# Program-order scheduling of the tensor engine across the main projection and attention loop

A Trainium2 kernel in Tile, reviewed for correctness before it was run.

## The reference

~~~python
import math
import jax
import jax.numpy as jnp
from jax import lax
import numpy as np
D_MODEL = 1024
BATCH = 1
SEQ = 2048
DEPTH = 1
DEC_BATCH = 8
DEC_SEQ = 16
PAST_LEN = 512
CHUNK = 64
Q_BLOCK = 128
N_HEADS_A = 4
HEAD_DIM_A = 64
WIDTH_A = N_HEADS_A * 2 * HEAD_DIM_A
N_HEADS_B = 8
HEAD_DIM_B = 64
WIDTH_B = N_HEADS_B * HEAD_DIM_B
IN_WIDTH = 4 * WIDTH_A + 4 * WIDTH_B + 2 * D_MODEL
ROPE_THETA = 10000.0
NORM_EPS = 1e-6
kernel_name = 'streaming_diff_stickbreak_hybrid'
def rms_norm(x, g):
    xf = x.astype(jnp.float32)
    y = xf * lax.rsqrt(jnp.mean(xf * xf, axis=-1, keepdims=True) + NORM_EPS)
    return (y * g.astype(jnp.float32)).astype(x.dtype)
def rope(x, pos):
    half = x.shape[-1] // 2
    inv = ROPE_THETA ** (-jnp.arange(half, dtype=jnp.float32) / half)
    ang = pos.astype(jnp.float32)[:, None] * inv[None, :]
    cos = jnp.cos(ang)[None, :, None, None, :]
    sin = jnp.sin(ang)[None, :, None, None, :]
    xf = x.astype(jnp.float32)
    x1, x2 = xf[..., :half], xf[..., half:]
    return jnp.concatenate([x1 * cos - x2 * sin, x2 * cos + x1 * sin], axis=-1).astype(x.dtype)
def adaln_modulate(x, c, norm_g, w_ada, b_ada):
    mod = c @ w_ada + b_ada
    shift, scale, gate = jnp.split(mod, 3, axis=-1)
    h = rms_norm(x, norm_g) * (1.0 + scale[:, None, :]) + shift[:, None, :]
    return h, gate[:, None, :]
def project_inputs(h, w_in, pos):
    b, s, _ = h.shape
    sizes = [WIDTH_A] * 4 + [WIDTH_B] * 4 + [D_MODEL] * 2
    idx = [int(i) for i in np.cumsum(sizes)[:-1]]
    qa, ka, va, za, qb, kb, vb, zb, ga, gb = jnp.split(h @ w_in, idx, axis=-1)
    qa = rope(qa.reshape(b, s, N_HEADS_A, 2, HEAD_DIM_A), pos)
    ka = rope(ka.reshape(b, s, N_HEADS_A, 2, HEAD_DIM_A), pos)
    va = va.reshape(b, s, N_HEADS_A, 2 * HEAD_DIM_A)
    qb = qb.reshape(b, s, N_HEADS_B, HEAD_DIM_B)
    kb = kb.reshape(b, s, N_HEADS_B, HEAD_DIM_B)
    vb = vb.reshape(b, s, N_HEADS_B, HEAD_DIM_B)
    return qa, ka, va, za, qb, kb, vb, zb, ga, gb
def diff_lambda(lq1, lk1, lq2, lk2, lam_init):
    f32 = jnp.float32
    return (jnp.exp(jnp.sum(lq1.astype(f32) * lk1.astype(f32)))
            - jnp.exp(jnp.sum(lq2.astype(f32) * lk2.astype(f32))) + lam_init)
def diff_attention(q, k, v, qpos, kpos, lam):
    s = jnp.einsum('bqhcd,bkhcd->bhcqk', q, k,
                   preferred_element_type=jnp.float32) * (HEAD_DIM_A ** -0.5)
    mask = (kpos // CHUNK)[None, :] <= (qpos // CHUNK)[:, None]
    p = jax.nn.softmax(jnp.where(mask, s, -jnp.inf), axis=-1)
    w = p[:, :, 0] - lam * p[:, :, 1]
    o = jnp.einsum('bhqk,bkhe->bqhe', w, v, preferred_element_type=jnp.float32)
    return o.astype(v.dtype)
def stick_breaking_attention(q, k, v, qpos, kpos):
    z = jnp.einsum('bqhd,bkhd->bhqk', q, k,
                   preferred_element_type=jnp.float32) * (HEAD_DIM_B ** -0.5)
    mask = kpos[None, :] < qpos[:, None]
    log_1m = jnp.where(mask, jax.nn.log_sigmoid(-z), 0.0)
    log_a = jax.nn.log_sigmoid(z) + lax.cumsum(log_1m, axis=3, reverse=True) - log_1m
    a = jnp.where(mask, jnp.exp(log_a), 0.0)
    o = jnp.einsum('bhqk,bkhd->bqhd', a, v, preferred_element_type=jnp.float32)
    return o.astype(v.dtype)
def merge_branches(oa, ob, za, zb, ga, gb, subln_g, lam_init, w_branch_a, w_branch_b, w_out):
    b, s = oa.shape[:2]
    oa = rms_norm(oa, subln_g) * (1.0 - lam_init)
    ya = (oa.reshape(b, s, WIDTH_A) * jax.nn.silu(za)) @ w_branch_a
    yb = (ob.reshape(b, s, WIDTH_B) * jax.nn.silu(zb)) @ w_branch_b
    return (jax.nn.sigmoid(ga) * ya + jax.nn.sigmoid(gb) * yb) @ w_out
def setup_inputs(seed: int = 0) -> dict:
    key = jax.random.key(seed)
    ks = jax.random.split(key, 24)
    f32 = jnp.float32
    nrm = lambda k, shape, s=1.0: (jax.random.normal(k, shape, f32) * s)
    return {
        'x_prompt': nrm(ks[0], (BATCH, SEQ, D_MODEL)),
        'x_sample': nrm(ks[1], (DEC_BATCH, DEC_SEQ, D_MODEL)),
        'c_prompt': nrm(ks[2], (BATCH, D_MODEL)),
        'c_sample': nrm(ks[3], (DEC_BATCH, D_MODEL)),
        'cache_a_k': nrm(ks[4], (DEPTH, DEC_BATCH, PAST_LEN, N_HEADS_A, 2, HEAD_DIM_A)),
        'cache_a_v': nrm(ks[5], (DEPTH, DEC_BATCH, PAST_LEN, N_HEADS_A, 2 * HEAD_DIM_A)),
        'cache_b_k': nrm(ks[6], (DEPTH, DEC_BATCH, PAST_LEN, N_HEADS_B, HEAD_DIM_B)),
        'cache_b_v': nrm(ks[7], (DEPTH, DEC_BATCH, PAST_LEN, N_HEADS_B, HEAD_DIM_B)),
        'norm_g': 1.0 + nrm(ks[8], (DEPTH, D_MODEL), 0.1),
        'w_ada': nrm(ks[9], (DEPTH, D_MODEL, 3 * D_MODEL), 0.5 * D_MODEL ** -0.5),
        'b_ada': nrm(ks[10], (DEPTH, 3 * D_MODEL), 0.02),
        'w_in': nrm(ks[11], (DEPTH, D_MODEL, IN_WIDTH), D_MODEL ** -0.5),
        'lambda_q1': nrm(ks[12], (DEPTH, HEAD_DIM_A), 0.1),
        'lambda_k1': nrm(ks[13], (DEPTH, HEAD_DIM_A), 0.1),
        'lambda_q2': nrm(ks[14], (DEPTH, HEAD_DIM_A), 0.1),
        'lambda_k2': nrm(ks[15], (DEPTH, HEAD_DIM_A), 0.1),
        'subln_g': 1.0 + nrm(ks[16], (DEPTH, 2 * HEAD_DIM_A), 0.1),
        'w_branch_a': nrm(ks[17], (DEPTH, WIDTH_A, D_MODEL), WIDTH_A ** -0.5),
        'w_branch_b': nrm(ks[18], (DEPTH, WIDTH_B, D_MODEL), WIDTH_B ** -0.5),
        'w_out': nrm(ks[19], (DEPTH, D_MODEL, D_MODEL), D_MODEL ** -0.5),
        'final_g': 1.0 + nrm(ks[20], (D_MODEL,), 0.1),
    }
def reference(x_prompt, x_sample, c_prompt, c_sample, cache_a_k, cache_a_v, cache_b_k, cache_b_v,
              norm_g, w_ada, b_ada, w_in, lambda_q1, lambda_k1, lambda_q2, lambda_k2, subln_g,
              w_branch_a, w_branch_b, w_out, final_g):
    bp, sp, _ = x_prompt.shape
    ns = x_sample.shape[1]
    past = cache_a_k.shape[2]
    pos_p = jnp.arange(sp, dtype=jnp.int32)
    pos_s = past + jnp.arange(ns, dtype=jnp.int32)
    kpos_s = jnp.arange(past + ns, dtype=jnp.int32)
    n_blocks = sp // Q_BLOCK
    xp, xs = x_prompt, x_sample
    pak, pav, pbk, pbv = [], [], [], []
    sak, sav, sbk, sbv = [], [], [], []
    for l in range(DEPTH):
        lam_init = 0.8 - 0.6 * math.exp(-0.3 * l)
        lam = diff_lambda(lambda_q1[l], lambda_k1[l], lambda_q2[l], lambda_k2[l], lam_init)
        h, gate = adaln_modulate(xp, c_prompt, norm_g[l], w_ada[l], b_ada[l])
        qa, ka, va, za, qb, kb, vb, zb, ga, gb = project_inputs(h, w_in[l], pos_p)
        def block(i):
            start = i * Q_BLOCK
            qpos = start + jnp.arange(Q_BLOCK, dtype=jnp.int32)
            oa_blk = diff_attention(lax.dynamic_slice_in_dim(qa, start, Q_BLOCK, axis=1),
                                    ka, va, qpos, pos_p, lam)
            ob_blk = stick_breaking_attention(lax.dynamic_slice_in_dim(qb, start, Q_BLOCK, axis=1),
                                              kb, vb, qpos, pos_p)
            return oa_blk, ob_blk
        oa, ob = lax.map(block, jnp.arange(n_blocks, dtype=jnp.int32))
        oa = jnp.moveaxis(oa, 0, 1).reshape(bp, sp, N_HEADS_A, 2 * HEAD_DIM_A)
        ob = jnp.moveaxis(ob, 0, 1).reshape(bp, sp, N_HEADS_B, HEAD_DIM_B)
        xp = xp + gate * merge_branches(oa, ob, za, zb, ga, gb, subln_g[l], lam_init,
                                        w_branch_a[l], w_branch_b[l], w_out[l])
        pak.append(ka)
        pav.append(va)
        pbk.append(kb)
        pbv.append(vb)
        h, gate = adaln_modulate(xs, c_sample, norm_g[l], w_ada[l], b_ada[l])
        qa, ka, va, za, qb, kb, vb, zb, ga, gb = project_inputs(h, w_in[l], pos_s)
        oa = diff_attention(qa, jnp.concatenate([cache_a_k[l], ka], axis=1),
                            jnp.concatenate([cache_a_v[l], va], axis=1), pos_s, kpos_s, lam)
        ob = stick_breaking_attention(qb, jnp.concatenate([cache_b_k[l], kb], axis=1),
                                      jnp.concatenate([cache_b_v[l], vb], axis=1), pos_s, kpos_s)
        xs = xs + gate * merge_branches(oa, ob, za, zb, ga, gb, subln_g[l], lam_init,
                                        w_branch_a[l], w_branch_b[l], w_out[l])
        sak.append(ka)
        sav.append(va)
        sbk.append(kb)
        sbv.append(vb)
    y_prompt = rms_norm(xp, final_g)
    y_sample = rms_norm(xs, final_g)
    return (y_prompt, y_sample,
            jnp.stack(pak), jnp.stack(pav), jnp.stack(pbk), jnp.stack(pbv),
            jnp.stack(sak), jnp.stack(sav), jnp.stack(sbk), jnp.stack(sbv))
_drawn_inputs = setup_inputs
def setup_inputs(seed=0):
    import zlib
    import numpy as np
    out = dict(_drawn_inputs(seed))
    spreads = {}
    factors = {'lambda_q1': 4.805,
     'lambda_q2': 200.0,
     'lambda_k2': 3.5,
     'subln_g': 3.066,
     'cache_b_k': 2.897}
    for name, (base, spread) in spreads.items():
        noise = np.random.default_rng([zlib.crc32(name.encode()), seed]).standard_normal(out[name].shape)
        drawn = base * np.exp(spread * noise) if base else spread * noise
        out[name] = jnp.asarray(drawn.astype(out[name].dtype))
    for name, factor in factors.items():
        out[name] = (out[name] * factor).astype(out[name].dtype)
    return out
~~~

## The kernel before

This version passed the check below.

Parts that the change does not touch are left out, as marked.

~~~python
import math
from contextlib import ExitStack
import numpy as np
import concourse.bass as bass
import concourse.tile as tile
from concourse import mybir
from concourse._compat import with_exitstack
F32 = mybir.dt.float32
F16 = mybir.dt.float16
BF16 = mybir.dt.bfloat16
I32 = mybir.dt.int32
AF = mybir.ActivationFunctionType
ALU = mybir.AluOpType
AX = mybir.AxisListType
NOSYNC = mybir.DependencyInfo(mybir.DependencyClass.NoSync, mybir.DependencyReason.DATA)
P = 128
D = 1024
KT = D // P
SEQ = 2048
NB = 8
NS = 16
PAST = 512
NT = SEQ // P
GROUPS = [(0, 512), (512, 512), (1024, 512), (1536, 512), (2048, 128)]
EPS = 1e-6
LAM_INIT = 0.8 - 0.6 * math.exp(-0.3 * 0)
NEG = -3.0e38
STICK = 14
SEG = 8
PV_LAG = 30.0
PIECE, CHUNK, PV_A, PV_B = 0.44, 0.22, 0.17, 0.085
WT_BUFS = 5
SC_BUFS = 6
W_READY = 9
WIDE_BUFS = 6
P0_AT = 2.0, 4.0, 6.0
K_BUFS = 6
V_BUFS = 23
S_TILES = 13
S_PERIOD = 6
S_LONG = 10
H_AT = 2
Q_BUFS = 6
TR_AFTER = 5
LEAD = 5.0
TILE_TIME = 0.6
SAMPLE_TIME = 0.3
GATES = [(u // 2 * 512, u % 2 * 512) for u in range(8)]
C_ROPE = 0
C_ID = C_ROPE + 17 * 96
C_MA = C_ID + 128
C_MB = C_MA + 64
C_MAS = C_MB + 128
C_MBS = C_MAS + 128
C_SEL = C_MBS + 128
C_PAR = C_SEL + 256
C_N = C_PAR + 2
def shape_constants():
    half = 32
    inv = (10000.0 ** (-np.arange(half, dtype=np.float64) / half)).astype(np.float32)
    pos = np.concatenate([np.arange(SEQ), np.tile(PAST + np.arange(NS), NB)]).astype(np.float32)
# ... lines 62 to 77 left out
    return c
def interleaved(*streams):
    order = []
    for i, pieces in enumerate(streams):
# ... lines 82 to 91 left out
def layer_kernel(ctx: ExitStack, tc: tile.TileContext, a: dict):
    nc = tc.nc
    V, S, G, T = nc.vector, nc.scalar, nc.gpsimd, nc.tensor
    load = nc.sync.dma_start
    last_table = [None]
    def act(**kw):
        i = S.activation(**kw)
        if last_table[0] is not None:
            tc.add_manual_dep(i.ins, last_table[0].ins.name, NOSYNC, reason="table order")
# ... lines 101 to 138 left out
    dram = ctx.enter_context(tc.tile_pool(name="dram", bufs=1, space=bass.MemoryType.DRAM))
    hT_d = [dram.tile([P, w // P, 2, KT, P], F16, name=f"hT_d{g}") for g, (_, w) in enumerate(GROUPS)]
    o_d = [dram.tile([P, D], F32, name=f"o_d{t}") for t in range(NT + 1)]
    z_d = [dram.tile([P, D], F32, name=f"z_d{t}") for t in range(NT + 1)]
    g_d = [dram.tile([P, 2 * D], F32, name=f"g_d{t}") for t in range(NT + 1)]
    s_d = [dram.tile([P, 8, P], F16, name=f"s_d{u}") for u in range(8)]
    gate_d = dram.tile([9, D], F32, name="gate_d")
    keys_d = {(n, h, i): dram.tile([P, 16, P], F16, name=f"keys_{n}{h}{i}") for n in ("ak", "bk") for h in range(4) for i in range(4)}
    con = ctx.enter_context(tc.tile_pool(name="con", bufs=1))
    ps = ctx.enter_context(tc.tile_pool(name="ps", bufs=2, space=bass.MemoryType.PSUM))
    tiny = ctx.enter_context(tc.tile_pool(name="tiny", bufs=6))
    unit = ctx.enter_context(tc.tile_pool(name="unit", bufs=2))
    c01 = ctx.enter_context(ExitStack())
    def buffers_of_4k(name, n):
        pool = ctx.enter_context(tc.tile_pool(name=name, bufs=1, side="right", reuse_waits="tile"))
        return [pool.tile([P, 1024], F32, name=f"{name}{i}") for i in range(n)]
    free = buffers_of_4k("wa", 8)
    hs = buffers_of_4k("hs", 3)
    kvp = c01.enter_context(tc.tile_pool(name="kvp", bufs=2))
    stg = c01.enter_context(tc.tile_pool(name="stg", bufs=2))
    BANKS = {"mm": 2, "s": 3, "t": 1, "o": 2}
    def bank(tag, dt=F32):
        return ps.tile([P, 512 if dt == F32 else 1024], dt, tag=tag, name=f"ps_{tag}", bufs=BANKS[tag])
    ident = con.tile([P, P], F32, name="ident")
    load(out=ident, in_=a["shapes"][:, C_ID : C_ID + P])
    sel = con.tile([16, P], F32, name="sel")
    id16 = con.tile([P, P], F16, name="id16")
    V.tensor_copy(out=id16, in_=ident)
    idb = con.tile([P, P], BF16, name="idb")
    V.tensor_copy(out=idb, in_=ident)
    masks = con.tile([P, C_SEL - C_MA], BF16, name="masks")
# ... lines 170 to 173 left out
    ones = con.tile([P, P], F32, name="ones")
    V.memset(ones, 1.0)
    zero_t = con.tile([P, 1], F32, name="zero_t")
# ... lines 177 to 181 left out
    def scales(square, pool, name, n=1):
        tag = "sc" if n == 1 else f"sc{n}"
        kw = {} if n == 1 else dict(bufs=1)
        q = tiny.tile([P, n], F32, tag=tag + "_q", name="sc_q", **kw)
        V.tensor_scalar(out=q, in0=square, scalar1=2.0 ** -46, scalar2=None, op0=ALU.max)
        f = tiny.tile([P, n], I32, tag=tag + "_f", name="sc_f", **kw)
        V.tensor_scalar(out=f, in0=q.bitcast(I32), scalar1=24, scalar2=None, op0=ALU.logical_shift_right)
        e = tiny.tile([P, 2 * n], I32, tag=tag + "_e", name="sc_e", **kw)
        V.tensor_scalar(out=e[:, 0:n], in0=f, scalar1=-1.0, scalar2=204.0, op0=ALU.mult, op1=ALU.add)
        V.tensor_scalar(out=e[:, n : 2 * n], in0=f, scalar1=50.0, scalar2=None, op0=ALU.add)
        s = pool.tile([P, 2 * n], I32, tag=name, name=name)
        V.tensor_scalar(out=s, in0=e, scalar1=23, scalar2=None, op0=ALU.logical_shift_left)
        return s.bitcast(F32)
    def rsqrt(sums, n, width, pool, name):
        m, tag = (4, "rs") if n <= 4 else (n, f"rs{n}")
        kw = {} if n <= 4 else dict(bufs=1)
        q = tiny.tile([P, m], F32, tag=tag + "_q", name="rs_q", **kw)[:, 0:n]
        V.tensor_scalar(out=q, in0=sums, scalar1=1.0 / width, scalar2=EPS, op0=ALU.mult, op1=ALU.add)
        i = tiny.tile([P, m], I32, tag=tag + "_i", name="rs_i", **kw)[:, 0:n]
        V.tensor_scalar(out=i, in0=q.bitcast(I32), scalar1=1, scalar2=None, op0=ALU.logical_shift_right)
        y = pool.tile([P, m], I32, tag=name, name=name)[:, 0:n]
        V.tensor_scalar(out=y, in0=i, scalar1=-1.0, scalar2=1597463007.0, op0=ALU.mult, op1=ALU.add)
        y = y.bitcast(F32)
        t = tiny.tile([P, m], F32, tag=tag + "_t", name="rs_t", **kw)[:, 0:n]
# ... lines 206 to 211 left out
    def rsqrt_one(sums, width, pool, name):
        c = tiny.tile([P, 4], F32, tag="r1", name="r1")
# ... lines 214 to 217 left out
        y = pool.tile([P, 1], I32, tag=name, name=name)
# ... lines 219 to 228 left out
    def sum_squares(src, n, dst, width=1024, scale=1.0):
        for i in range(0, n, width):
            junk = tiny.tile([P, width], F16, tag="junk", name="junk", bufs=1)
# ... lines 232 to 234 left out
    def add_up(acc, n):
        if n == 1:
            return acc[:, 0:1]
        col = tiny.tile([P, 1], F32, tag="col", name="col")
        V.tensor_reduce(out=col, in_=acc[:, 0:n], axis=AX.X, op=ALU.add)
        return col
    def add_up_all(acc):
        col = tiny.tile([P, acc.shape[1]], F32, tag="cols", name="cols", bufs=1)
# ... lines 243 to 252 left out
    lam = con.tile([P, 1], F32, name="lam")
    ls_i = con.tile([P, 2], I32, name="ls_i")
    ls = ls_i.bitcast(F32)
    nlam = con.tile([P, 1], F32, name="nlam")
    g8 = con.tile([P, 1], F32, name="g8")
    nh2 = con.tile([P, 1], F32, name="nh2")
    sh_box = []
    units = [None] * 8
    def prepare_unit(u, keep=None):
        h, kind = u // 2, u % 2
        U = dict(h=h, kind=kind, u=u, w=[], wg=[], bufs=[])
# ... lines 264 to 275 left out
        def norm(name, k, i):
            if k == 0:
                U[name + "acc"] = unit.tile([P, 4], F32, tag=name + "acc", name=name + "acc")
# ... lines 279 to 286 left out
        def bounds():
            fsq = total(add_up(U["wacc"], 4))
            U["sw"] = scales(fsq, unit, "sw")
            U["fsq"] = unit.tile([P, 1], F32, tag="fsq", name="fsq")
# ... lines 291 to 314 left out
    def finish_unit(u):
        U = units[u]
        sw, sh = U["sw"], sh_box[0]
        sc = con.tile([P, 7], F32, name=f"usc{u}")
# ... lines 319 to 331 left out
    wsums = con.tile([P, 16], F32, name="wsums")
    cexp = con.tile([P, 8, 4], I32, name="cexp")
    csums = con.tile([P, 8, 4], F32, name="csums")
    osums = con.tile([P, NT + 1, 4], F32, name="osums")
    qs = c01.enter_context(tc.tile_pool(name="qs", bufs=1))
    qbuf = [qs.tile([P, 2, 2, 2, 64], F16, name=f"qbuf{i}") for i in range(2)]
# ... lines 338 to 345 left out
    def project(U, t):
# ... lines 347 to 349 left out
        def start():
# ... lines 351 to 357 left out
            if kind == 0:
                box["r"] = stg.tile([P, 96], F32, tag="rope", name="rope")
# ... lines 360 to 371 left out
        def finish():
            p, s2, s = box["p"], sc[:, 2:3], sq[:, 0:1]
            pr = stg.tile([P, 512], F32, tag="pr", name="pr", bufs=3)
# ... lines 375 to 378 left out
            else:
                S.activation(out=pr[:, P:384], in_=p[:, P:384], func=AF.Identity, scale=sc[:, 1:2])
                assert t % len(rings) not in silu_z
                silu_z[t % len(rings)] = rings[t % len(rings)]
                S.activation(out=rings[t % len(rings)], in_=p[:, 384:512], func=AF.Identity, scale=sc[:, 1:2])
            qb = qbuf[t % len(qbuf)]
            k16 = stg.tile([P, 2, 2, 64], F16, tag="k16", name="k16")
            vt = kvp.tile([P, 2, 2, 64], F16, tag="v", name="v", bufs=V_BUFS)
# ... lines 387 to 393 left out
            if kind == 0:
                cosT, sinT = box["r"][:, 0:32], box["r"][:, 32:96]
                x4 = pr[:, 0:256].rearrange("p (c f d) -> p c f d", c=4, f=2)
                rot = stg.tile([P, 256], F32, tag="rot", name="rot")
                r2 = stg.tile([P, 256], F32, tag="r2", name="r2", bufs=1)
# ... lines 399 to 436 left out
    def transpose_qk(U, t):
        g, i = t // 4, t % 4
        q16, k16 = U.pop(("q16", t)), U.pop(("k16", t))
        pt = bank("t", F16)
        for c in range(2):
# ... lines 442 to 446 left out
        if t == NT:
            sam = stg.tile([P, 6, P], F16, tag="sam", name="sam", bufs=1)
            qst, kst = sam[:, 0:4, :], sam[:, 4:6, :]
        else:
            if i == 0:
                U["k"][g] = kvp.tile([P, 2, 512], F16, tag="k", name="k", bufs=K_BUFS)
            U["q", t] = qst = stg.tile([P, 4, P], F16, tag="qst", name="qst", bufs=Q_BUFS)
# ... lines 454 to 459 left out
    def new_job(U, t, c, nb, pool=None):
        segs = [(0, nb)] if t == NT else [(lo, min(lo + SEG, nb)) for lo in range(0, nb, SEG)]
        return dict(U=U, t=t, c=c, pool=pool, segs=[dict(lo=lo, hi=hi) for lo, hi in segs])
    def buffers(job, seg):
        if "p" not in seg:
            for x in "pn":
                if job["t"] == NT:
                    seg[x] = job["pool"].tile([P, 5 * P], F32, tag="dsc", name="dsc", bufs=4)
                else:
                    seg[x] = scp.tile([P, SEG * P + 4], F32, tag=x, name="sc_" + x, bufs=SC_BUFS)
    def evacuate(job, seg, c, p, lo, n, sc_pos, sc_neg, ch):
        buffers(job, seg)
        if job["U"]["kind"] == 0:
            if "mx" not in job:
                job["mx"] = tiny.tile([P, 2, 4], F32, tag="mx", name="mx")
                job["nch"] = 0
            job["nch"] = max(job["nch"], ch + 1)
            dst = seg[("p", "n")[c]]
            V.tensor_scalar(out=dst[:, lo : lo + n], in0=p[:, 0:n], scalar1=sc_pos, scalar2=None,
                            op0=ALU.mult, op1=ALU.max, accum_out=job["mx"][:, c, ch : ch + 1])
        else:
            act(out=seg["p"][:, lo : lo + n], in_=p[:, 0:n], func=AF.Sigmoid, scale=sc_pos)
            act(out=p[:, 0:n], in_=p[:, 0:n], func=AF.Sigmoid, scale=sc_neg)
    def turn(job, seg, scale=None):
# ... lines 484 to 486 left out
        hi, lo, src = w16[:, 0:nk], w16[:, nk : 2 * nk], seg["p"][:, 0:nk]
        if scale is None:
            S.copy(out=hi, in_=src)
            V.tensor_tensor(out=lo, in0=src, in1=hi, op=ALU.subtract)
        else:
            split(hi, lo, src, scale, S)
        if job["t"] == NT:
            seg["wt"] = job["pool"].tile([P, 10, P], F16, tag="dwt", name="dwt", bufs=2)
        else:
            seg["wt"] = wtp.tile([P, 2 * SEG, P], F16, tag="wt", name="wt", bufs=WT_BUFS)
        nc.sync.dma_start_transpose(out=seg["wt"][:, 0 : 2 * nb, :], in_=w16[:, 0 : 2 * nk])
        if job["t"] < NT:
            cost = (PV_A, PV_B)[job["U"]["kind"]]
            due.extend((spent[0] + PV_LAG, cost, fn) for fn in pv(job, seg))
    def softmax_pair(job):
        segs = job["segs"]
        nm = tiny.tile([P, 2], F32, tag="nm", name="nm")
        V.tensor_reduce(out=nm, in_=job["mx"][:, :, 0 : job["nch"]], axis=AX.X, op=ALU.max, negate=True)
        l = tiny.tile([P, 2, 2], F32, tag="l", name="l")
        for i, seg in enumerate(segs):
# ... lines 507 to 510 left out
        r = tiny.tile([P, 3], F32, tag="r", name="r")
# ... lines 512 to 522 left out
    def stick(seg, later, lo, n, src):
        nk = (seg["hi"] - seg["lo"]) * P
        dst = seg["n"]
        if lo + n == nk and later is None:
            first = 2.0 ** STICK
        else:
# ... lines 529 to 533 left out
    def stick_weights(job, seg, later):
        m = (seg["hi"] - seg["lo"]) * P - (later is None)
        p, n = seg["p"], seg["n"]
        G.tensor_tensor(out=p[:, 0:m], in0=p[:, 0:m], in1=n[:, 1 : m + 1], op=ALU.mult)
        turn(job, seg)
    def scores(U, t, jobs):
# ... lines 540 to 543 left out
        def chunk(c, ch):
# ... lines 545 to 550 left out
            T.matmul(p[:, 0:n], qst[:, c, :], kk[:, c, 0:n], start=True, stop=False)
            T.matmul(p[:, 0:n], qst[:, 2 + c, :], kk[:, c, 0:n], start=False, stop=not diag)
            if diag:
                m = mask_a if kind == 0 else mask_b
                T.matmul(p[:, n - m.shape[1] : n], idb, m, start=False, stop=True)
            evacuate(job, seg, c, p, ch * 512 - seg["lo"] * P, n, sc[:, 3:4], sc[:, 4:5], ch)
            if kind == 0:
                if diag and c == 1:
                    softmax_pair(job)
                return
# ... lines 561 to 563 left out
            if ch * 4 == seg["lo"]:
                if later is not None:
                    stick_weights(job, later, None)
                if i == 0:
                    stick_weights(job, seg, later)
        def silu():
            z = silu_z[t % len(rings)]
            sg = stg.tile([P, 256], F32, tag="r2", name="r2", bufs=1)[:, 0:P]
# ... lines 572 to 576 left out
    def natural(U, t, po, pool=stg):
        kind = U["kind"]
        o = pool.tile([P, P], F32, tag="o", name="o")
# ... lines 580 to 583 left out
        ob = pool.tile([P, P], F32, tag="ob", name="ob", bufs=1)
# ... lines 585 to 588 left out
        if t < NT:
            G.tensor_tensor(out=o, in0=o, in1=silu_z.pop(t % len(rings)), op=ALU.mult)
        return o
    def store(U, t, o):
# ... lines 593 to 596 left out
    def pv_block(job, seg, po, wj, vt, first, last):
# ... lines 598 to 602 left out
        else:
            T.matmul(po[:, c * P : (c + 1) * P], wt[:, wj, :], vt[:, c, :, :], start=first, stop=False)
            T.matmul(po[:, c * P : c * P + 64], wt[:, nb + wj, :], vt[:, c, 0, :], start=False, stop=last)
    due, spent = [], [0.0]
    def pv(job, seg):
        U, t, c, i = job["U"], job["t"], job["c"], job["segs"].index(seg)
# ... lines 609 to 611 left out
        def block(j):
            first, last = i == first_seg and j == 0, i == last_seg and j == nb - 1
            if first and (U["kind"] == 0 or c == 0):
                U["po", t] = bank("o")
            pv_block(job, seg, U["po", t], j, U["v"][seg["lo"] + j], first, last)
            if last and (U["kind"] == 0 or c == 1):
                store(U, t, natural(U, t, U.pop(("po", t))))
        return [lambda j=j: block(j) for j in range(nb)]
    def give(order, costs):
        for i, weight, fn in order:
            fn()
            spent[0] += weight * costs[i]
            while due and due[0][0] <= spent[0]:
                _, cost, product = due.pop(0)
                product()
                spent[0] += cost
    def cache_column(name, h):
        return "ab".index(name[0]) * 4 + h
    def sample(U, dec, qpad, cs, vs, parity):
# ... lines 631 to 635 left out
        def fetch():
            box["s"] = sam = dec.tile([P, 8, P], F16, tag="dsam", name="dsam", bufs=2)
            load(out=sam, in_=s_d[U["u"]])
            box["f"] = f = dec.tile([P, 4], F32, tag="dsf", name="dsf", bufs=2)
# ... lines 640 to 646 left out
        def keys(i):
            box["k", i] = kt = dec.tile([P, 8, 2, P], F16, tag="dks", name="dks", bufs=4)
            nc.sync.dma_start_transpose(out=kt.rearrange("p j c n -> p (j c) n"), in_=keys_d[nk, h, i].rearrange("p j n -> p (j n)"))
        def cache(j):
            box["vc", j] = vc = dec.tile([P, NB, P], F32, tag="dc", name="dc", bufs=4)
            load(out=vc, in_=values_by_block[nv][:, j, :, h * P : (h + 1) * P])
        def values(j):
            box["v", j] = v16 = dec.tile([P, NB, 2, P], F16, tag="v16c", name="v16c", bufs=3)
            split(v16[:, :, 0, :], v16[:, :, 1, :], box.pop(("vc", j)), sv, S)
        def scores_all():
            box["jobs"] = [new_job(U, t, c, 5, dec) for c in range(heads)]
# ... lines 658 to 665 left out
            for c in range(2):
                pc = bank("s")
                for b in range(2):
                    for f in range(2):
                        for i in range(4):
                            T.matmul(pc[i * 32 : i * 32 + 32, :], qpad[:, f * 2 + c, 2 * i + b, :], box["k", i][:, b * 4 : b * 4 + 4, c, :],
                                     start=(b == 0 and f == 0), stop=(b == 1 and f == 1))
                job = box["jobs"][c % heads]
                seg = job["segs"][0]
# ... lines 675 to 682 left out
        def output_cached(j):
            if j == 0:
                box["po"] = bank("t")
            vs = box.pop(("v", j))
            w = P // heads
            for vf, wf in ((0, 0), (1, 0), (0, 1)):
                for c, job in enumerate(box["jobs"]):
                    for i in range(4):
                        rows = slice(i * 32, i * 32 + 32)
                        T.matmul(box["po"][rows, c * P : c * P + 2 * w], job["segs"][0]["wt"][:, wf * 5 + j, rows],
                                 vs[:, 2 * i : 2 * i + 2, vf, c * w : c * w + w],
                                 start=(j == 0 and vf == 0 and wf == 0 and c == 0), stop=(j == 3 and wf == 1 and c == heads - 1))
        def finish():
            po = bank("s")
# ... lines 697 to 704 left out
            store(U, t, o)
        def one(fn, *args):
            return (1.0, lambda: fn(*args))
        steps = [[] for _ in range(S_LONG)]
        steps[0] += [one(fetch)]
        for i in range(4):
            steps[i // 2] += [one(keys, i)]
            steps[3 + i // 2] += [one(cache, i)]
            steps[6 + i // 2] += [one(values, i)]
            steps[7 + i // 2] += [one(output_cached, i)]
        steps[2] += [one(queries)]
        steps[4] += [one(scores_all)]
        steps[9] += [one(finish)]
        return steps
    def norms():
        srcs = [w[:, k, :] for w in (w_ba, w_bb) for k in range(4)] + [w_out[:, k, :] for k in range(KT)]
# ... lines 721 to 724 left out
        def one(k):
            if loaded:
                st, dst, scale = loaded.pop(0)
                sum_squares(st, 1024, dst, scale=scale)
                free.append(st)
            if k < len(srcs):
                src, dst, scale = srcs[k]
                st = free.pop(0)
                load(out=st if len(src.shape) == 2 else st.rearrange("p (j n) -> p j n", n=P), in_=src)
                loaded.append((st, dst, scale))
        fetched, squared = [], []
        def fetch(name, h, i):
            st = free.pop(0)
            src = caches[name][:, i * 8 : i * 8 + 8, h * P : (h + 1) * P]
            load(out=st.rearrange("p (j n) -> p j n", n=P), in_=src)
            fetched.append((st, name, h, i))
        def square():
            acc = tiny.tile([P, 1], F32, tag="cacc", name="cacc", bufs=2)
            sum_squares(fetched[0][0], 1024, acc)
            squared.append((*fetched.pop(0), acc))
        def halve():
            st, name, h, i, acc = squared.pop(0)
            c = tiny.tile([P, 3], I32, tag="csc", name="csc", bufs=2)
            f = cexp[:, cache_column(name, h), i : i + 1]
            V.tensor_scalar(out=c[:, 0:1].bitcast(F32), in0=total(acc, 1, "s"), scalar1=2.0 ** -46, scalar2=None, op0=ALU.max)
            V.tensor_scalar(out=f, in0=c[:, 0:1], scalar1=24, scalar2=None, op0=ALU.logical_shift_right)
            V.tensor_scalar(out=c[:, 1:2], in0=f, scalar1=-1.0, scalar2=204.0, op0=ALU.mult, op1=ALU.add)
            V.tensor_scalar(out=c[:, 2:3], in0=c[:, 1:2], scalar1=23, scalar2=None, op0=ALU.logical_shift_left)
            to = free.pop(0)
            w = P // 2
            x = to.bitcast(F16).rearrange("p (j f n) -> p j f n", f=2, n=w)
# ... lines 756 to 758 left out
            free.append(to)
        todo = [(name, h, i) for name in ("ak", "bk") for h in range(4) for i in range(4)]
        def stages(k):
            if k > 1:
                halve()
            if 0 < k <= len(todo):
                square()
            if k < len(todo):
                fetch(*todo[k])
        return [lambda k=k: one(k) for k in range(len(srcs) + 1)], [lambda k=k: stages(k) for k in range(len(todo) + 2)]
    steps = [(u, t) for u in range(8) for t in [NT] + list(range(NT))]
    back = []
    spare, cached = norms()
    line = []
    def begin(u, t):
        if t == NT:
            if u > 0:
                free.extend(units[u - 1]["bufs"])
            finish_unit(u)
    def projection(m):
        u, t = steps[m]
        made = []
        def piece(i):
            if i == 0:
                begin(u, t)
                made.extend(project(units[u], t))
            if i == H_AT and not at_hand and m + 1 < len(steps) and steps[m + 1] not in ahead:
                fetch_h(*steps[m + 1])
            made[i]()
        return [lambda i=i: piece(i) for i in range(12 + 3 * GATES[u][1] // 128)]
    starts = []
    for m in range(len(steps)):
        starts.append(len(line))
        for i, fn in enumerate(projection(m)):
            line.append((m, fn))
            if i == TR_AFTER and m > 0:
                line.append((m - 1, lambda m=m: transpose_qk(units[steps[m - 1][0]], steps[m - 1][1])))
    line.append((len(steps) - 1, lambda: transpose_qk(units[7], NT - 1)))
    starts.append(len(line))
    at = [0]
    def position(x):
        m = min(int(x), len(steps) - 1)
        return starts[m] + (starts[m + 1] - starts[m]) * (x - m)
    def take(target, need):
        i = at[0]
        out = []
        while i < len(line) and (i < target or any(m <= need for m, _ in line[i : i + 14])):
            out.append((1.0, line[i][1]))
            i += 1
        at[0] = i
        return out
    def norm_at(u, t):
        return u < 7 and t < NT and (t >= 7 if u == 0 else t >= 9 or u == 6)
    def keys_at(u, t):
        return u in (1, 3, 5) and t < 8 or u in (2, 4, 6) and 9 <= t < 13
    def duration(t):
        return SAMPLE_TIME if t == NT else TILE_TIME + (t + 1) / 4
    ab = con.tile([P, 2, KT, 9], F32, name="ab")
    with tc.tile_pool(name="p0", bufs=1) as p0:
        first_x = [free.pop() for _ in range(4)]
        cs = first_x[3][0:16, :]
        load(out=cs[0:1, :], in_=a["c_prompt"])
        load(out=cs[1:9, :], in_=a["c_sample"])
        def wide_tile():
            return p0.tile([P, KT, 256], F32, tag="wide", name="wide", bufs=WIDE_BUFS)
        def hp_tile(dt):
            hp = p0.tile([P, 4096], F32, tag="hp", name="hp", bufs=3)
            return hp.bitcast(dt) if dt != F32 else hp
        def load_x(t0, n, bufs=None):
            xs = []
            for i in range(n):
                if bufs is not None:
                    xs.append(bufs[i])
                else:
# ... lines 833 to 846 left out
        bgT = p0.tile([P, 32], F32, name="bgT")
# ... lines 848 to 858 left out
        le = p0.tile([P, 2], F32, name="le")
# ... lines 860 to 863 left out
        lb = p0.tile([P, 1], F32, name="lb")
        V.tensor_scalar(out=lb, in0=lam, scalar1=-1.0, scalar2=None, op0=ALU.mult)
        V.tensor_tensor(out=lb, in0=lb, in1=lam, op=ALU.max)
        V.tensor_scalar(out=lb, in0=lb, scalar1=1.0, scalar2=None, op0=ALU.add)
        lf = p0.tile([P, 1], I32, name="lf")
        V.tensor_scalar(out=lf, in0=lb.bitcast(I32), scalar1=23, scalar2=None, op0=ALU.logical_shift_right)
        lx = p0.tile([P, 2], I32, name="lx")
# ... lines 871 to 879 left out
        cT = p0.tile([P, KT, 32], F32, name="cT")
        V.memset(cT, 0.0)
        V.tensor_copy(out=cT[:, :, 0:9], in_=pt[:, 0 : KT * 16].rearrange("p (k r) -> p k r", r=16)[:, :, 0:9])
        mod = p0.tile([P, 24, 9], F32, name="mod")
        def modulation(n):
            pw = bank("mm")
            two = hp_tile(F32).rearrange("p (i k n) -> p i k n", i=2, k=KT) if n < 2 else None
            for i in range(2):
                wa = wide_tile() if two is None else two[:, i, :, :]
                load(out=wa, in_=w_ada[:, :, n * 512 + i * 256 : n * 512 + (i + 1) * 256])
                for k in range(KT):
                    T.matmul(pw[k % 4 * 32 : k % 4 * 32 + 32, i * 256 : (i + 1) * 256], cT[:, k, :], wa[:, k, :], start=(k < 4), stop=(k >= 4))
            ms = p0.tile([P, 512], F32, tag="tmp", name="tmp", bufs=2)
# ... lines 893 to 899 left out
        def normed(g):
# ... lines 901 to 903 left out
            def square(i):
                if i == 0:
                    box["ss"] = p0.tile([P, 4], F32, tag="ss", name="ss", bufs=2)
                sum_squares(xs[g][i], D, box["ss"][:, i : i + 1])
                if i == nt - 1:
                    box["r"] = rsqrt(box["ss"][:, 0:nt], nt, D, p0, "rstd")
                    diags[g] = p0.tile([P, 4, P], F32, tag="diag", name="diag", bufs=2)
            def diagonal(i):
                V.tensor_scalar(out=diags[g][:, i, :], in0=ident, scalar1=box["r"][:, i : i + 1], scalar2=None, op0=ALU.mult)
            if g not in xs:
                xs[g] = load_x(t0 // P, nt)
            return [(1.0, lambda i=i: square(i)) for i in range(nt)] + [(0.2, lambda i=i: diagonal(i)) for i in range(nt)]
        for n in range(4):
            modulation(n)
        xs[0] = load_x(0, 4, first_x)
        early = prepare_unit(0, hp_tile(F32).rearrange("p (a n) -> p a n", n=1024))
        interleave(normed(4))
        b1 = p0.tile([P, 8], F32, name="b1")
# ... lines 922 to 927 left out
        mcol = p0.tile([P, 2], F32, name="mcol")
        V.tensor_reduce(out=mcol[:, 0:1], in_=ab[:, 0, :, :].rearrange("p k r -> p (k r)"), axis=AX.X, op=ALU.max,
                        apply_absolute_value=True)
        jb = first[:, D + 832 : D + 832 + KT * 9]
# ... lines 932 to 934 left out
        mx1 = p0.tile([1, 1], F32, name="mx1")
        V.tensor_reduce(out=mx1, in_=pm2[0:1, 0:P], axis=AX.X, op=ALU.max)
        V.tensor_scalar(out=mx1, in0=mx1, scalar1=mx1[:, 0:1], scalar2=2048.0, op0=ALU.mult, op1=ALU.mult)
        V.tensor_scalar(out=mcol[:, 1:2], in0=mcol[:, 1:2], scalar1=2.0, scalar2=None, op0=ALU.mult)
# ... lines 939 to 946 left out
        minus_b = p0.tile([P, KT], F32, name="minus_b")
        V.tensor_scalar(out=minus_b, in0=ab[:, 1, :, 0], scalar1=-1.0, scalar2=None, op0=ALU.mult)
        interleave(normed(0))
        for fn in early[0:5]:
            fn()
        def modulated(g):
            t0, w = GROUPS[g]
            nt = w // P
            box = {}
            def piece(k):
# ... lines 957 to 963 left out
                tmp = p0.tile([P, 512], F32, tag="tmp", name="tmp", bufs=2)
# ... lines 965 to 998 left out
        interleave(modulated(4))
        interleave([(1.0, fn) for fn in early[5:]], modulated(0), normed(1))
        free.extend(first_x)
        for g in range(1, 4):
            beside = normed(g + 1) if g < 3 else gates()
            if g == 3:
                for m in range(3):
                    fetch_h(*steps[int(P0_AT[-1]) + m])
            interleave(modulated(g), beside, take(position(P0_AT[g - 1]), -1))
    at_hand.clear()
    scp, wtp = (c01.enter_context(tc.tile_pool(name=n, bufs=1, reuse_waits="tile")) for n in ("scp", "wtp"))
    (gts,) = buffers_of_4k("gt", 1)
    szs = wtp.tile([P, 4, P], F32, name="szs")
    rings = [szs[:, i, :] for i in range(4)] + [gts[:, i * P : (i + 1) * P] for i in range(4, 8)]
    free += buffers_of_4k("wb", 8)
    whole = sum(duration(t) for _, t in steps)
    past = 0.0
    cuts = None
    branch_weights = list(range(8))
    L = {}
    def cut(dst, st, src, k, j, s, n):
# ... lines 1020 to 1028 left out
    def inputs(t):
# ... lines 1030 to 1049 left out
        sq = tiny.tile([P, 2], F32, tag="usq", name="usq")
# ... lines 1051 to 1054 left out
        split(u16[:, 0, :], u16[:, 1, :], o, sc[:, 0:1], S)
        f = unit.tile([P, 2], F32, tag="fuy", name="fuy", bufs=4)
        V.tensor_scalar(out=f[:, 0:1], in0=sc[:, 2:3], scalar1=sc[:, 1:2], scalar2=L["s"][0][:, 1:2], op0=ALU.mult, op1=ALU.mult)
        V.tensor_tensor(out=f[:, 1:2], in0=sc[:, 3:4], in1=L["s"][1][:, 1:2], op=ALU.mult)
        return dict(u16=u16, u=L["u"][len(begun) % 2], f=f, g=gs)
    def opened(st):
        for g in st["g"]:
            act(out=g, in_=g, func=AF.Sigmoid)
    def turned(st):
        st["u"] = st["u"].bitcast(F16).rearrange("p (k n) -> p k n", n=P)
        for half in range(2):
            transposed(st["u16"], st["u"], half)
    tiles = list(range(NT - 1)) + [NT, NT - 1]
    states, begun = {}, []
    def branch_weight():
        i = branch_weights.pop(0)
        if i == 0:
            L["wsq"] = con.tile([P, 1], F32, name="wsq")
            V.tensor_copy(out=L["wsq"], in_=total(add_up(wsums[:, 0:8], 8)))
            L["s"] = [scales(L["wsq"], con, "s_w0"), scales(total(add_up(wsums[:, 8:16], 8)), con, "s_w8")]
            L["sa"] = con.tile([P, 1], F32, name="sa")
            V.tensor_tensor(out=L["sa"], in0=L["s"][0][:, 0:1], in1=g8, op=ALU.mult)
            L["wb"] = []
        br, k, j = i // 4, i // 2 % 2 * 2, i % 2
        st, dst = free.pop(0), free.pop(0)
        L["wb"].append(cut(dst.bitcast(F16), st, (w_ba, w_bb)[br], k, j, (L["sa"], L["s"][0][:, 0:1])[br], i // 2))
        free.append(st)
    def early_work():
        free.extend(units[7]["bufs"])
        def first(t):
            if "orms" not in L:
                L["orms"] = rsqrt(osums[:, 0:NT, :].rearrange("p t h -> p (t h)"), 4 * NT, P, con, "orms")
            states[t] = inputs(t)
            if t == tiles[0]:
                turned(states[t])
                opened(states[t])
        def rest():
            L["g"], L["u"], (L["y"], L["y16"]) = free[0:4], free[4:6], free[6:8]
        return [branch_weight for _ in branch_weights] + [rest] + [lambda t=t: first(t) for t in tiles[0:2]]
    for n in range(len(steps) + 2):
        made, qk = [], []
        if n < len(steps):
            u, t = steps[n]
            past += duration(t)
            if t == (3 if u == 0 else NT) and u < 7:
                back += prepare_unit(u + 1)
            if u == 7 and not back and not spare and not cached and len(branch_weights) > 1:
                branch_weight()
            for fn in back[: -(-len(back) // max(1, (W_READY if u else W_READY + 2) - t % NT))]:
                back.pop(0)()
            for todo, here in ((spare, norm_at), (cached, keys_at)):
                if todo and here(u, t):
                    left = sum(here(*step) for step in steps[n:])
                    for _ in todo[: -(-len(todo) // left)]:
                        todo.pop(0)()
            if t < NT:
                qk = scores(units[u], t, made)
        target = position(len(steps) * past / whole + LEAD)
        pieces = take(target, min(n + 1, len(steps) - 1))
        if at[0] == len(line) and not pieces and not spare and not cached:
            if cuts is None:
                cuts = early_work()
            pieces = [(1.0, fn) for fn in cuts[: -(-len(cuts) // (len(steps) + 2 - n))]]
            del cuts[: len(pieces)]
            if n == len(steps) + 1:
                pieces += [(PV_B / PIECE, fn) for _, _, fn in due]
                due.clear()
        give(interleaved(pieces, qk), (PIECE, CHUNK))
    c01.close()
    with ExitStack() as c2:
        def pool2(name, bufs):
            return c2.enter_context(tc.tile_pool(name=name, bufs=bufs, reuse_waits="tile"))
        dec = pool2("dec", 1)
        res = pool2("res", 1)
        s2 = pool2("s2", 2)
        wb, (s_b, s_o) = L["wb"], L["s"]
        vs = scales(total(add_up_all(csums), 8), res, "s_c", 8)
        inv = res.tile([P, 8, 4], I32, name="inv")
        V.tensor_scalar(out=inv, in0=cexp, scalar1=50.0, scalar2=None, op0=ALU.add)
        V.tensor_scalar(out=inv, in0=inv, scalar1=23, scalar2=None, op0=ALU.logical_shift_left)
        cs = res.tile([P, 8], F32, name="cs")
        for i in range(4):
            V.tensor_copy(out=cs[i * 32 : i * 32 + 32, :], in_=inv.bitcast(F32)[i * 32 : i * 32 + 32, :, i])
        wo = []
        for j in range(2):
            for k in range(0, KT, 2):
                st = s2.tile([P, D], F32, tag="x", name="x", bufs=2)
                wo.append(cut(res.tile([P, 2048], F16, name=f"wo{len(wo)}"), st, w_out, k, j, s_o[:, 0:1], k // 2))
        gate = res.tile([P, D], F32, name="gate")
        fg = gts
        def gate_rows(i, n):
            pg = bank("t")
            gsm = s2.tile([P, 512], F32, tag="sg", name="gsm", bufs=2)
            load(out=gsm[0:9, :], in_=gate_d[:, n * 512 : (n + 1) * 512])
            m = 9 if i else 1
            T.matmul(pg, sel[0:9, :] if i else ones[0:1, :], gsm[0:m, :], start=True, stop=True)
            return pg
        def branches(st):
            def half(j, br):
                c = slice(j * 512, (j + 1) * 512)
                g = st["g"][j][:, br, :]
                pb = bank("mm")
                n = 0
                for wi, ui in ((0, 0), (0, 1), (1, 0)):
                    for k in range(4):
                        T.matmul(pb, st["u"][:, ui * 8 + br * 4 + k, :], wb[br * 4 + k // 2 * 2 + j][:, wi, k % 2, :], start=(n == 0), stop=(n == 11))
                        n += 1
# ... lines 1162 to 1173 left out
        def output(t, st, box):
            def half(j):
                if j == 0:
                    box["x"] = s2.tile([P, D], F32, tag="x", name="x2", bufs=2)
# ... lines 1178 to 1186 left out
                m = s2.tile([P, 512], F32, tag="sg", name="m", bufs=2)
# ... lines 1188 to 1194 left out
        def normed_rows(t, box):
            x = box["x"]
            acc = tiny.tile([P, 1], F32, tag="facc", name="facc")
# ... lines 1198 to 1201 left out
        qpad = res.tile([P, 4, NB, 32], F16, name="qpad")
        G.memset(qpad, 0.0)
        parity = res.tile([P, 2], F32, name="parity")
        load(out=parity, in_=a["shapes"][:, C_PAR : C_PAR + 2])
        lane = []
        for u in range(8):
            for i, pieces in enumerate(sample(units[u], dec, qpad, cs, vs, parity)):
                if S_PERIOD * u + i == len(lane):
                    lane.append([])
                lane[S_PERIOD * u + i] += pieces
        def aside(n):
            m = -(-len(lane) // max(1, S_TILES - n))
            made = [piece for pieces in lane[:m] for piece in pieces]
            del lane[:m]
            return made
        for n in range(2):
            S.copy(out=gate[:, n * 512 : (n + 1) * 512], in_=gate_rows(0, n))
        load(out=fg, in_=a["final_g"].rearrange("(o d) -> o d", o=1).to_broadcast([P, D]))
        boxes = [{} for _ in tiles]
        for n in range(NT + 3):
# ... lines 1222 to 1231 left out
            if 0 < n <= NT + 1:
                work += output(tiles[n - 1], states.pop(tiles[n - 1]), boxes[n - 1])
            if n <= NT:
                work.append((0.9, lambda n=n: turned_y(states[tiles[n]])))
            interleave(work, aside(n))
_INS = ['x_prompt', 'x_sample', 'c_prompt', 'c_sample', 'cache_a_k', 'cache_a_v', 'cache_b_k', 'cache_b_v',
        'norm_g', 'w_ada', 'b_ada', 'w_in', 'lambda_q1', 'lambda_k1', 'lambda_q2', 'lambda_k2', 'subln_g',
        'w_branch_a', 'w_branch_b', 'w_out', 'final_g']
_OUTS = [(1, 2048, 1024), (8, 16, 1024),
         (1, 1, 2048, 4, 2, 64), (1, 1, 2048, 4, 128), (1, 1, 2048, 8, 64), (1, 1, 2048, 8, 64),
         (1, 8, 16, 4, 2, 64), (1, 8, 16, 4, 128), (1, 8, 16, 8, 64), (1, 8, 16, 8, 64)]
def kernel(**inputs):
# ... lines 1244 to 1247 left out
    for name in _INS + ["shapes"]:
        v = shape_constants() if name == "shapes" else np.ascontiguousarray(inputs[name])
        arrays[f"in_{name}_dram"] = v
        aps[name] = nc.dram_tensor(f"in_{name}_dram", v.shape, mybir.dt.from_np(v.dtype), kind="ExternalInput").ap()
    for i, shape in enumerate(_OUTS):
        aps[f"out_{i}"] = nc.dram_tensor(f"out_{i}_dram", shape, F32, kind="ExternalOutput").ap()
    with tile.TileContext(nc, schedule_with_timeline_sim=True) as tc:
        layer_kernel(tc, aps)
    r = _run(nc, [arrays], core_ids=[0])
    return tuple(r.results[0][f"out_{i}_dram"] for i in range(len(_OUTS)))
~~~

## The change

The main loop emits projection pieces, score chunks and lagged weight-times-value products in an order balanced by the cost model in `give`. The change wraps that loop in `tc.manual_schedule(engines={mybir.EngineType.PE})`, so the tensor engine issues its instructions in the order written. The other engines stay with the automatic scheduler. The loop body is only indented; the aim is that the hand-made interleaving reaches the tensor engine unchanged.

~~~diff
--- before.py
+++ after.py
@@ -1090,37 +1090,38 @@
                 opened(states[t])
         def rest():
             L["g"], L["u"], (L["y"], L["y16"]) = free[0:4], free[4:6], free[6:8]
         return [branch_weight for _ in branch_weights] + [rest] + [lambda t=t: first(t) for t in tiles[0:2]]
-    for n in range(len(steps) + 2):
-        made, qk = [], []
-        if n < len(steps):
-            u, t = steps[n]
-            past += duration(t)
-            if t == (3 if u == 0 else NT) and u < 7:
-                back += prepare_unit(u + 1)
-            if u == 7 and not back and not spare and not cached and len(branch_weights) > 1:
-                branch_weight()
-            for fn in back[: -(-len(back) // max(1, (W_READY if u else W_READY + 2) - t % NT))]:
-                back.pop(0)()
-            for todo, here in ((spare, norm_at), (cached, keys_at)):
-                if todo and here(u, t):
-                    left = sum(here(*step) for step in steps[n:])
-                    for _ in todo[: -(-len(todo) // left)]:
-                        todo.pop(0)()
-            if t < NT:
-                qk = scores(units[u], t, made)
-        target = position(len(steps) * past / whole + LEAD)
-        pieces = take(target, min(n + 1, len(steps) - 1))
-        if at[0] == len(line) and not pieces and not spare and not cached:
-            if cuts is None:
-                cuts = early_work()
-            pieces = [(1.0, fn) for fn in cuts[: -(-len(cuts) // (len(steps) + 2 - n))]]
-            del cuts[: len(pieces)]
-            if n == len(steps) + 1:
-                pieces += [(PV_B / PIECE, fn) for _, _, fn in due]
-                due.clear()
-        give(interleaved(pieces, qk), (PIECE, CHUNK))
+    with tc.manual_schedule(engines={mybir.EngineType.PE}):
+        for n in range(len(steps) + 2):
+            made, qk = [], []
+            if n < len(steps):
+                u, t = steps[n]
+                past += duration(t)
+                if t == (3 if u == 0 else NT) and u < 7:
+                    back += prepare_unit(u + 1)
+                if u == 7 and not back and not spare and not cached and len(branch_weights) > 1:
+                    branch_weight()
+                for fn in back[: -(-len(back) // max(1, (W_READY if u else W_READY + 2) - t % NT))]:
+                    back.pop(0)()
+                for todo, here in ((spare, norm_at), (cached, keys_at)):
+                    if todo and here(u, t):
+                        left = sum(here(*step) for step in steps[n:])
+                        for _ in todo[: -(-len(todo) // left)]:
+                            todo.pop(0)()
+                if t < NT:
+                    qk = scores(units[u], t, made)
+            target = position(len(steps) * past / whole + LEAD)
+            pieces = take(target, min(n + 1, len(steps) - 1))
+            if at[0] == len(line) and not pieces and not spare and not cached:
+                if cuts is None:
+                    cuts = early_work()
+                pieces = [(1.0, fn) for fn in cuts[: -(-len(cuts) // (len(steps) + 2 - n))]]
+                del cuts[: len(pieces)]
+                if n == len(steps) + 1:
+                    pieces += [(PV_B / PIECE, fn) for _, _, fn in due]
+                    due.clear()
+            give(interleaved(pieces, qk), (PIECE, CHUNK))
     c01.close()
     with ExitStack() as c2:
         def pool2(name, bufs):
             return c2.enter_context(tc.tile_pool(name=name, bufs=bufs, reuse_waits="tile"))
~~~

## The check

The check is the build for the chip, then a run in the instruction-level simulator with its race detector on. The run must end, and the outputs must be finite and agree with the reference within bounds. The ways it can end:

A. it passes
B. a data race: two accesses to the same memory (SBUF, PSUM or DRAM) that nothing orders, a PSUM bank conflict among them
C. a semaphore race: a wait that different increments can meet, or an increment or clear that is not ordered with a wait and can change what the wait sees
D. deadlock or hang: instructions wait on each other for ever, whether the build finds the cycle, the simulator stops, or the run times out
E. NaN or inf turns up in an output or on the way
F. wrong values: finite, but they differ from the reference by more than the check allows
G. a read of memory that was never written or still holds another tile's data, or an access out of bounds
H. the build refuses the kernel: no space, an operand or instruction that the hardware rules do not allow, or a check of the builder such as low-precision accumulation
I. the chip stops the program with an error

## The review, before the run

The arithmetic, shapes, tiles and dtypes are those of the passing version. The change removes the scheduler's freedom to move a ready matmul ahead of a blocked one. The main question is whether the written PE order can run within the slots.

**PSUM in written order.**
- `mm` (2 banks): `line` is linear, so a projection finishes before the next one begins. Safe as far as shown.
- `t` (1 bank): in `transpose_qk` it is taken and drained within one function. Safe as far as shown.
- `o` (2 banks): `due` is first in, first out, so a tile's output closes before the next one opens. Safe.
- `s` (3 banks): released by `evacuate` and, for kind 1, `stick`. Both need score buffers, so this depends on the next chain.

**Score buffers, `wt` and the lagged products.** `turn` writes `seg["wt"]` (`WT_BUFS = 5`) by DMA from `w16`. The view `w16` appears to lie in the segment's `n` buffer (`SC_BUFS = 6`). A `wt` slot returns only after the `pv` matmuls. These are written once `due[0][0] <= spent[0]`, which is `PV_LAG = 30.0` after the turn. About 5 + 6 = 11 segments can therefore wait between scoring and product, plus three chunks held in `s`.

- Unit duration is 0.3 + 16·0.6 + 136/4 = 43.9. An odd unit's projection step has about 25 pieces, or 11 units of `spent`; an even unit's has 13, or 5.7.
- End of an odd unit before the last: with each chunk's weight taken as 1, tiles 13 to 15 cost about 13.4, 14.1 and 14.8. With four segments per tile, 10 to 11 wait. This just fits.
- Even units: one or two segments per tile, so fewer wait. Safe.

**Tail of unit 7.** The target is `len(steps) * past / whole + LEAD` with `LEAD = 5.0`, so `line` runs out when 5/17 of a unit (12.9) remains. Tiles 13, 14 and 15 last 13.05 together, so `line` is nearly exhausted after tile 12.
- Tiles 13 to 15 then have almost no projection pieces. With each chunk's weight taken as 1, each adds about eight chunks at 0.22 plus one or two pieces at 0.44, or 2.2 to 2.6.
- Set `spent` to 0 at the end of tile 12. Turns fall near 0 and −10 for tile 12, and near −20.6 and −30 for tile 11.
- Tile 11's first head falls due around 0 and adds about 1. By the end of tile 15 `spent` is only about 9, while tile 11's second head is due at about 9.4, with each chunk's weight taken as 1.
- On that count, segments whose products are still unwritten: 2 (tile 11) + 4 + 4 + 4 + 4 = 18, against 11 places.
- Those products are written only at `n == len(steps) + 1`, by `pieces += [(PV_B / PIECE, fn) for _, _, fn in due]`, after every score matmul of tiles 14 and 15.

With PE in order, five old segments fill `wt` and six more hold all the `n` buffers, up to tile 14's first head. Its low segment gets no `n` slot, so `stick` cannot drain PSUM. Three `s` banks fill and PE stops on a later tile 14 chunk. The product that would free a `wt` slot sits behind that chunk on PE, which closes a cycle: PE → `s` → `n` → `wt` → PE. Doubling the chunk weights still leaves about 16 waiting. Before the change, the scheduler could issue the ready products first.

**Value tiles.** `V_BUFS = 23` is tight around step 8 of a unit. A late value write there does not by itself stop PE from reaching the old products.

**Other risks.** Dependencies and semaphores are still generated, so a data or semaphore race is unlikely. No read loses its producer. Numerics are unchanged: the Trainium skill's PSUM page says accumulation follows the first-matmul flags, and each accumulation group keeps its written order. The `manual_schedule` call is not defined in the visible code, so a refusal or looser semantics remains possible.

Least trusted: the last three tiles of unit 7, where the lag counter almost stops while segments keep arriving.

A 17%, B 2%, C 1%, D 70%, E 0.5%, F 1%, G 1%, H 7%, I 0.5%

Forecast: D.

## The result

The version deadlocked.

~~~text
DeadlockException: Deadlock detected!
Tile wt_21955 (needed by I-21956, InstDmaTransposeAnt from kernel.py::497) is waiting for a slot of tag 'wt' (without tag= or offset=, a tile's tag is its name) of pool 'wtp' (bufs=5); all of that tag's slots are held by wt_21774, wt_21779, wt_21899, wt_21904, wt_21950.
Tile sc_n_22102 (needed by I-22105, InstTensorCopy from kernel.py::531) is waiting for a slot of tag 'n' of pool 'scp' (bufs=6); all of that tag's slots are held by sc_n_21936, sc_n_21972, sc_n_21986, sc_n_22015, sc_n_22029, sc_n_22058.
Tile ps_s_22135 (needed by I-22136, InstMatmult from kernel.py::551) is waiting for a slot of tag 's' of pool 'ps' (bufs=3); all of that tag's slots are held by ps_s_22098, ps_s_22107, ps_s_22126.
If the tiles on a line above must be live at the same time, raise bufs= for their tag or give some of them another tag.
  line 1255, in kernel: with tile.TileContext(nc, schedule_with_timeline_sim=True) as tc:
~~~

## Why

**The fault.** `with tc.manual_schedule(engines={mybir.EngineType.PE}):` makes the tensor engine follow the written order over the whole loop. The written order sends score matmuls ahead of the older products that would free the buffers those scores need.

**Who holds what, in code order.**
- `turn` makes a `wt` tile (`WT_BUFS = 5`) and queues its products at `spent[0] + PV_LAG`. Only those later tensor-engine products read the tile, so they release it.
- Held `wt`: 21774 and 21779, 21899 and 21904, then 21950. The waiter 21955 follows 21950 by five. One `stick_weights` call shows five numbered things: multiply, copy, subtract, tile, DMA transpose. Each pair is therefore the two segments of one kind 1 head, and the waiter is the low segment of the third head.
- Held `n` (`SC_BUFS = 6`): 21936, made before that waiting `wt`, then 21972, 21986, 22015, 22029 and 22058. The waiter is `sc_n_22102`, needed at line 531 in `stick`.
- Held `s` (3 banks): 22098, 22107, 22126. Bank 22098, two matmuls, then the `p` and `n` tiles lead to 22102, so this bank waits for that `n`. The two later banks also go through `stick`.
- The last waiter is I-22136, the first score matmul (line 551), on `ps_s_22135`.

**The cycle.** I-22136 waits for an `s` bank. The bank waits for an `n` slot. The oldest `n` waits for its transpose into a `wt` slot, if `w16` lies in that buffer; the line is left out, but the message fits. The `wt` slot waits for products.

No line names tag `o`, `mm`, `t` or `v`, so no product is shown waiting for a slot there. What remains is that the products stand behind I-22136 in tensor-engine order.

**Why they are written so late.** `give` takes a product out of `due` only when `due[0][0] <= spent[0]`, and `spent` grows only with pieces, chunks and products. When projection pieces run out, chunks add only 0.22 times their weight each against a lag of 30. The rest are written at `n == len(steps) + 1`, after all scores.

The review counts 18 waiting segments against 5 + 6 places. The message has that shape: five `wt`, then one low segment, two full heads and one high segment in `n`, with the next low segment refused.

The `n` numbers 21972, 22015 and 22058 are 43 apart. A four-chunk head needs about 40 from the visible code. That leaves almost no room for projection pieces or products in between, which fits the tail. From 22058 to 22102 the code shown needs 14, so about 30 numbers of other work stand there; the message does not say which.

**Repair.** None is shown. The smallest is to remove the `with` line and undo the indentation. That is the version before, which passed: the scheduler could issue ready products before blocked scores. It removes the imposed order, so it cures this deadlock.

To keep the fixed order, `give` could also release products once the waiting blocks pass a limit, for example `while due and (due[0][0] <= spent[0] or len(due) > 32):`. At eight blocks per segment that is about four segments, and more where segments are short (not run). Raising both `WT_BUFS` and `SC_BUFS` by enough might also do; each buffer takes about 4 KiB per partition, and the free space is not shown (not run).

The loop body is only indented: the order in which it writes scores and products is the same as in the version that passed, where the scheduler was free to reorder it.

**Not settled.** The numbers do not name the unit or tile. The last tiles of unit 7 rest on the review's arithmetic and the regular spacing. What lies beyond this stop, no run shows.

## On a chip

The build stops here, so no program reaches a chip. If this order were emitted it would be expected to hang, because the Trainium skill's page "TensorE: Matmul & The Clock Gate" says matmuls start and finish in program order, so a product could not pass the blocked score matmul; this rests on that page and the build message, not on a chip run.

## The review in hindsight

The review was right in letter and cause. The deciding step was to compare the lag with the growth of `spent` once `line` is nearly used up: "By the end of tile 15 `spent` is only about 9, while tile 11's second head is due at about 9.4." From that it counted 18 segments against 11 places and named the chain PE, `s`, `n`, `wt`, PE.

The message shows the same three tags. Its holders fit the predicted split: five `wt` slots, six `n` slots ending with a head's high segment, the following low segment refused, and three `s` banks full.

The placing of `w16` in the `n` buffer was marked as apparent only, and the message agrees with it. The tile and unit named were not printed by the tool, so that part is supported but not confirmed. No flaw shows in the named cause. The exact tiles are less sure: `wt` 21899 and 21950 are 51 apart, little more than one bare head, while the review's count makes them the two heads of tile 12, about ten units of `spent` apart. The heads held may be later ones than it names.

## What to carry to other kernels

When a change pins an engine to the written order, the written order itself must run within the slots; that the same code passed under a scheduler free to reorder does not show this. For each tag of each pool, count the tiles made before the instruction that frees the oldest one is written, and compare that count with `bufs`; where the write that waits for the slot is on an engine that is not pinned, add the places of the tag it holds back, as the review does with 5 + 6. Do it at the tail as well as in the steady state: a lag measured in work done stretches when the work that advances it runs out.
